# A change to a kernel

A Trainium2 kernel in raw Bass. Each change is traced through the code before it is run; then its result is given, and at the end why.

## The inputs

From the reference program:

~~~python
D_MODEL = 1024
BATCH = 1
SEQ = 256
DEPTH = 1
DEC_BATCH = 1
DEC_SEQ = 32
PAST_LEN = 256
CHUNK = 64
EPS = 1e-6
D_POOL = D_MODEL // 2
POOL_WINDOWS = (2, 4, 8, 16)
POOL_GROUPS = len(POOL_WINDOWS)
POOL_GW = D_POOL // POOL_GROUPS
POOL_OUT_GW = D_MODEL // POOL_GROUPS
POOL_PAD = max(POOL_WINDOWS) - 1
D_CONV = D_MODEL // 2
CONV_WIDTH = 31
CONV_PAD = CONV_WIDTH - 1
N_EXPERTS = 32
TOP_K = 4
D_FF = D_MODEL
SWIGLU_LIMIT = 7.0
SWIGLU_ALPHA = 1.702
D_IN = D_POOL + 2 * D_CONV
kernel_name = "hybrid_pool_conformer_moe_stream_step"
_drawn_inputs = setup_inputs
def setup_inputs(seed: int = 0) -> dict:
    key = jax.random.key(seed)
    ks = jax.random.split(key, 32)
    f32 = jnp.float32
    def nrm(k, shape, scale):
        return jax.random.normal(k, shape, f32) * scale
    D = D_MODEL
    return {
        "x_prompt": nrm(ks[0], (BATCH, SEQ, D), 1.0),
        "x_sample": nrm(ks[1], (DEC_BATCH, DEC_SEQ, D), 1.0),
        "state_pool": nrm(ks[2], (DEPTH, DEC_BATCH, POOL_PAD, D_POOL), 1.0),
        "state_conv": nrm(ks[3], (DEPTH, DEC_BATCH, CONV_PAD, D_CONV), 1.0),
        "c_prompt": nrm(ks[4], (BATCH, D), 1.0),
        "c_sample": nrm(ks[5], (DEC_BATCH, D), 1.0),
        "norm1_g": 1.0 + nrm(ks[6], (DEPTH, D), 0.02),
        "norm2_g": 1.0 + nrm(ks[7], (DEPTH, D), 0.02),
        "final_g": 1.0 + nrm(ks[8], (D,), 0.02),
        "w_ada": nrm(ks[9], (DEPTH, D, 6 * D), 0.3 * D ** -0.5),
        "b_ada": nrm(ks[10], (DEPTH, 6 * D), 0.02),
        "w_in": nrm(ks[11], (DEPTH, D, D_IN), D ** -0.5),
        "pool_w": nrm(ks[12], (DEPTH, POOL_GROUPS, POOL_GW, POOL_OUT_GW), POOL_GW ** -0.5),
        "pool_scale": 1.0 + nrm(ks[13], (DEPTH, D), 0.02),
        "conv_dw": nrm(ks[14], (DEPTH, CONV_WIDTH, D_CONV), CONV_WIDTH ** -0.5),
        "conv_b": nrm(ks[15], (DEPTH, D_CONV), 0.02),
        "conv_ln_g": 1.0 + nrm(ks[16], (DEPTH, D_CONV), 0.02),
        "conv_ln_b": nrm(ks[17], (DEPTH, D_CONV), 0.02),
        "conv_w_out": nrm(ks[18], (DEPTH, D_CONV, D), D_CONV ** -0.5),
        "gate_w": nrm(ks[19], (DEPTH, D, 2 * D), D ** -0.5),
        "gate_b": nrm(ks[20], (DEPTH, 2 * D), 0.02),
        "w_out": nrm(ks[21], (DEPTH, D, D), D ** -0.5),
        "router_w": nrm(ks[22], (DEPTH, D, N_EXPERTS), D ** -0.5),
        "router_b": nrm(ks[23], (DEPTH, N_EXPERTS), 0.01),
        "exp_w_gate": nrm(ks[24], (DEPTH, N_EXPERTS, D, D_FF), D ** -0.5),
        "exp_b_gate": nrm(ks[25], (DEPTH, N_EXPERTS, D_FF), 0.01),
        "exp_w_up": nrm(ks[26], (DEPTH, N_EXPERTS, D, D_FF), D ** -0.5),
        "exp_b_up": nrm(ks[27], (DEPTH, N_EXPERTS, D_FF), 0.01),
        "exp_w_down": nrm(ks[28], (DEPTH, N_EXPERTS, D_FF, D), D_FF ** -0.5),
        "exp_b_down": nrm(ks[29], (DEPTH, N_EXPERTS, D), 0.01),
    }
def setup_inputs(seed=0):
    import zlib
    import numpy as np
    out = dict(_drawn_inputs(seed))
    spreads = {}
    factors = {'state_pool': 3.946,
     'norm2_g': 4.665,
     'final_g': 8.887,
     'pool_scale': 7.116,
     'conv_b': 8.0,
     'conv_ln_g': 8.0,
     'conv_ln_b': 8.0,
     'gate_b': 8.0,
     'router_b': 4.356,
     'exp_b_gate': 31.609,
     'exp_b_up': 32.96,
     'exp_b_down': 64.0}
    for name, (base, spread) in spreads.items():
        noise = np.random.default_rng([zlib.crc32(name.encode()), seed]).standard_normal(out[name].shape)
        drawn = base * np.exp(spread * noise) if base else spread * noise
        out[name] = __import__('jax').numpy.asarray(drawn.astype(out[name].dtype))
    for name, factor in factors.items():
        out[name] = (out[name] * factor).astype(out[name].dtype)
    return out
~~~

## The kernel

This version passes the check below. Parts that the changes do not touch are left out, as marked.

~~~python
from contextlib import ExitStack
import concourse.bass as bass
from concourse import mybir
F32 = mybir.dt.float32
I32 = mybir.dt.int32
ALU = mybir.AluOpType
ACT = mybir.ActivationFunctionType
AX = mybir.AxisListType.X
P = 128
D = 1024
KD = D // P
NP_TOK, NS_TOK = 256, 32
TOK = NP_TOK + NS_TOK
TT = 3
ROWS = [P, P, NS_TOK]
EPS = 1e-6
WINDOWS = (2, 4, 8, 16)
POOL_PAD = max(WINDOWS) - 1
WIDTH = 31
CONV_PAD = WIDTH - 1
DC = D // 2
CT = DC // P
E = 32
TOPK = 4
LIMIT = 7.0
FAR = 3.4028234e38
ALPHA = 1.702
SLOTS = 64
MAX_ITEMS_E = -(-TOK // SLOTS)
MAX_ITEMS = E + TOPK * TOK // SLOTS
N_TAB = MAX_ITEMS + 2
HALF = 512
PSEG = [(POOL_PAD, 0, NP_TOK), (2 * POOL_PAD + NP_TOK, NP_TOK, NS_TOK)]
CSEG = [(CONV_PAD, 0, NP_TOK), (2 * CONV_PAD + NP_TOK, NP_TOK, NS_TOK)]
PEXT = TOK + 2 * POOL_PAD
CEXT = TOK + 2 * CONV_PAD
CW = CEXT - CONV_PAD
RING = 12
SLOT = 2 * D
PIECES = 12
FRONT = ([("ada", 0, k) for k in range(KD)] + [("in", c, 0) for c in (4, 2, 5, 3, 0, 1)]
         + [piece for c in range(8) for piece in (("gate", c, 0), ("ada", 1 + c // 4, 2 * c % 8), ("ada", 1 + c // 4, 2 * c % 8 + 1))]
         + [("pool", 0, 0)] + [("conv", h, 0) for h in range(2)] + [("out", q, h) for q in range(2) for h in range(2)])
N_FRONT = len(FRONT)
F_END = -(-N_FRONT // RING) * RING
USES = [len([f for f in range(N_FRONT) if f % RING == s]) for s in range(RING)]
CONV_SPLIT = 18
STATES_AT, MEAN_AT, VAR_AT = (1, 2), 5, 7
WO_BANK = (5, 6, 4, 5)
ACC_BANK = (4, 7, 6, 5, 4, 7)
BC_BANK = (None, 4, 7)
C_N1, C_GB, C_PS, C_CB, C_LG, C_LB, N_COLS = 0, 8, 24, 32, 36, 40, 44
def build(nc, x_prompt, x_sample, state_pool, state_conv, c_prompt, c_sample, norm1_g, norm2_g, final_g,
          w_ada, b_ada, w_in, pool_w, pool_scale, conv_dw, conv_b, conv_ln_g, conv_ln_b, conv_w_out,
          gate_w, gate_b, w_out, router_w, router_b, exp_w_gate, exp_b_gate, exp_w_up, exp_b_up,
          exp_w_down, exp_b_down, y_prompt, y_sample, new_pool_p, new_conv_p, new_pool_s, new_conv_s):
    with ExitStack() as ctx:
        def sb(name, shape, dt=F32):
            return ctx.enter_context(nc.sbuf_tensor(name, shape, dt))
        def sem(name):
            return ctx.enter_context(nc.semaphore(name))
        ring = sb("ring", [P, RING, SLOT])
        x = sb("x", [P, TT, D])
        h2 = sb("h2", [P, TT, D])
        ident = sb("ident", [P, P])
        before = sb("before", [P, P])
        ones = sb("ones", [P, P])
        slot_no = sb("slot_no", [P, 2, SLOTS])
        pick = sb("pick", [P, 2, P])
        ada_sel = sb("ada_sel", [12, 12, 32])
        bada = sb("bada", [12, HALF])
        n2rows = sb("n2rows", [64, HALF])
        stage = sb("stage", [N_COLS, P])
        c_stage = sb("c_stage", [2 * KD, P])
        c_cols = sb("c_cols", [P, 2 * KD])
# ... lines 76 to 91 left out
        base = sb("base", [P, 2, E + 1])
# ... lines 93 to 99 left out
        def view(start, *shape):
            n = 1
            for s in shape:
                n *= s
            a = arena[:, start:start + n]
            if len(shape) == 2:
                a = a.rearrange("p (a b) -> p a b", b=shape[1])
            return a
# ... lines 108 to 114 left out
        rows = view(12276, 3, HALF)
# ... lines 116 to 122 left out
        g1b = view(0, 2, D)
        a2b = view(2304, 2, D)
        sh2b = view(4352, 2, D)
        g2b = view(9216, 2, D)
# ... lines 127 to 147 left out
        bank = [ctx.enter_context(nc.psum_tensor(f"bank{i}", [P, HALF], F32)) for i in range(8)]
# ... lines 149 to 158 left out
        n2_ld = sem("n2_ld")
# ... lines 160 to 164 left out
        const = sem("const")
# ... lines 166 to 180 left out
        ada_mm = sem("ada_mm")
        rows_ready = sem("rows_ready")
# ... lines 183 to 192 left out
        a2rows = sem("a2rows")
# ... lines 194 to 207 left out
        pm_mm = sem("pm_mm")
        pm_ev = sem("pm_ev")
        cm_mm = sem("cm_mm")
        cm_ev = sem("cm_ev")
        merged_ready = sem("merged_ready")
        h2_zero = sem("h2_zero")
        bc_mm = sem("bc_mm")
        bc_ev = sem("bc_ev")
        wo_mm = sem("wo_mm")
        wo_ev = sem("wo_ev")
        x2_ready = sem("x2_ready")
        ssq2 = sem("ssq2")
        sqrt_ready = sem("sqrt_ready")
        mean2 = sem("mean2")
# ... lines 222 to 259 left out
        scat_add = sem("scat_add")
        col_ready = sem("col_ready")
        ssq3 = sem("ssq3")
        sqrt3 = sem("sqrt3")
        y_ready = sem("y_ready")
        stored = sem("stored")
        wada_v = w_ada[0].rearrange("(k p) n -> k p n", p=P)
        win_v = w_in[0].rearrange("(k p) n -> p k n", p=P)
        gate_v = gate_w[0].rearrange("(k p) n -> p k n", p=P)
        poolw_v = pool_w[0].rearrange("g c o -> c g o")
        convw_v = conv_w_out[0].rearrange("(k p) n -> p k n", p=P)
        wout_v = w_out[0].rearrange("(k p) n -> p k n", p=P)
        wg_v = exp_w_gate[0].rearrange("e (k p) n -> e p k n", p=P)
# ... lines 273 to 287 left out
        def front_ready(eng, f):
            eng.wait_ge(slot_ld[f % RING], 16 * (f // RING + 1))
        first_of = {}
        for f, (kind, a, b) in enumerate(FRONT):
# ... lines 292 to 297 left out
        def turned(eng, t, half):
            eng.wait_ge(h2T_mm, 2 * t + 1 + half)
            if t < 2:
                src = bank[2 * t + half][:, :].rearrange("p (k n) -> p k n", n=P)
                dst = h2T[:, 4 * half:4 * half + 4, P * t:P * (t + 1)]
            else:
                src = bank[(7, 3)[half]][:, 0:4 * NS_TOK].rearrange("p (k n) -> p k n", n=NS_TOK)
                dst = h2T_s[:, 4 * half:4 * half + 4, :]
            if half == 0:
                nc.scalar.activation(dst, src, ACT.Copy).then_inc(h2T_ev[0], 1)
            else:
                nc.vector.tensor_copy(dst, src).then_inc(h2T_ev[1], 1)
        block = ctx.enter_context(nc.Block())
        @block.sync
        def _(sp):
            sp.dma_start(x[:, 0:2, :], x_prompt[0].rearrange("(t p) d -> p t d", p=P)).then_inc(x_ld, 16)
            sp.dma_start(x[0:NS_TOK, 2, :], x_sample[0]).then_inc(x_ld, 16)
            for f in range(N_FRONT):
                if f >= RING:
                    sp.wait_ge(piece_used, f - RING + 1)
                src, dst = front_piece(f)
                sp.dma_start(dst, src).then_inc(slot_ld[f % RING], 16)
            def expert(e, last_use):
                for i in range(PIECES):
                    sp.wait_ge(piece_used, last_use(i))
                    w = (wg_v, wu_v, wd_v)[i // 4]
                    sp.dma_start(ring[:, i, :].rearrange("p (k n) -> p k n", k=2),
                                 w[e][:, 2 * (i % 4):2 * (i % 4) + 2, :]).then_inc(slot_ld[i], 16)
            expert(0, lambda i: max(f for f in range(N_FRONT) if f % RING == i) + 1)
            sp.wait_ge(base_ready, 1)
            with sp.Fori(1, E) as e:
                at = sp.value_load(base_i[0:1, bass.ds(e, 1)], min_val=1, max_val=MAX_ITEMS)
                expert(e, lambda i: at * PIECES + (F_END - PIECES + i + 1))
            sp.dma_start(fgb, final_g.rearrange("(a d) -> a d", a=1).broadcast_to([P, D])).then_inc(fg_ld, 16)
            for t in range(TT):
                sp.wait_ge(y_ready, t + 1)
                dst = y_sample[0] if t == 2 else y_prompt[0, P * t:P * (t + 1), :]
                sp.dma_start(dst, ybuf[0:ROWS[t], t, :]).then_inc(stored, 16)
            sp.wait_ge(stored, 16 * (4 + TT))
        @block.gpsimd
        def _(pool):
            g = nc.gpsimd
            n = [0]
            def step(ins):
                n[0] += 1
                ins.then_inc(chain_p, 1)
                pool.wait_ge(chain_p, n[0])
            step(g.memset(ident[:, :], 0.0))
            g.affine_select(out=ident[:, :], in_=ident[:, :], compare_op=ALU.not_equal, fill=1.0, base=0,
                            pattern=[[-1, P]], channel_multiplier=1).then_inc(const, 1)
            g.memset(ones[:, :], 1.0).then_inc(const, 1)
            g.memset(cT[:, :, :], 0.0).then_inc(const, 1)
            step(g.memset(ada_sel[:, :, :], 0.0))
            g.affine_select(out=ada_sel[:, :, :], in_=ada_sel[:, :, :], compare_op=ALU.not_equal, fill=1.0,
                            base=0, pattern=[[-1, 12], [0, 32]], channel_multiplier=1).then_inc(const, 1)
            g.memset(up_ext[:, :, 0:POOL_PAD], 0.0).then_inc(const, 1)
            step(g.memset(before[:, :], 1.0))
            g.affine_select(out=before[:, :], in_=before[:, :], compare_op=ALU.is_gt, fill=0.0, base=0,
                            pattern=[[1, P]], channel_multiplier=-1).then_inc(const, 1)
            step(g.memset(pick[:, :, :], 0.0))
            for j in range(4):
                ins = g.affine_select(out=pick[:, :, :], in_=pick[:, :, :], compare_op=ALU.not_equal, fill=1.0,
                                      base=-32 * j, pattern=[[-1, 2], [0, P]], channel_multiplier=1)
                step(ins) if j < 3 else ins.then_inc(const, 1)
            step(g.iota(slot_i[:, :, :], pattern=[[0, 2], [1, SLOTS]], base=0, channel_multiplier=0))
            step(g.tensor_copy(slot_no[:, :, :], slot_i[:, :, :]))
            step(g.iota(part_i, pattern=[[0, SLOTS]], base=0, channel_multiplier=1))
            step(g.tensor_copy(part_no[:, :], part_i))
            for w in range(CT):
                step(g.tensor_scalar(invc[:, w, :], slot_no[:, 0, 0:16], 1.0, float(WINDOWS[w]), ALU.add, ALU.min))
            g.memset(dwc[:, :, :], 0.0).then_inc(const, 1)
            for w in range(CT):
                pool.wait_ge(pu_ready, w + 1)
# ... lines 371 to 405 left out
        def _(act):
            a = nc.scalar
            for at, src in ((0, c_prompt[0]), (KD, c_sample[0])):
                act.dma_start(c_stage[at:at + KD, :], src.rearrange("(k p) -> k p", p=P)).then_inc(c_ld, 16)
            small = [(C_N1, norm1_g[0], 8), (C_GB, gate_b[0], 16), (C_PS, pool_scale[0], 8), (C_CB, conv_b[0], 4),
                     (C_LG, conv_ln_g[0], 4), (C_LB, conv_ln_b[0], 4)]
            for at, src, k in small:
                act.dma_start(stage[at:at + k, :], src.rearrange("(k p) -> k p", p=P)).then_inc(cols_ld, 16)
            act.dma_start(bada[:, :], b_ada[0].rearrange("(k n) -> k n", n=HALF)).then_inc(ada_ld, 16)
            act.dma_start(dw_stage, conv_dw[0]).then_inc(dw_ld, 16)
            act.dma_start(pool_stage[0], state_pool[0, 0]).then_inc(st_ld, 16)
# ... lines 417 to 421 left out
            for j in range(2):
                for gg in range(2):
                    act.dma_start(n2rows[32 * j + gg:32 * j + gg + 1, :], n2[:, j, :]).then_inc(n2_ld, 16)
            act.dma_start(rw[:, :, :], router_w[0].rearrange("(k p) e -> p k e", p=P)).then_inc(router_ld, 16)
            act.dma_start(rb[:, :], router_b[0:1, :]).then_inc(router_ld, 16)
# ... lines 427 to 432 left out
            a.activation(stat[:, 4:7], stat[:, 8:11], ACT.Sqrt).then_inc(sqrt_ready, 1)
            act.wait_ge(ada_mm, 1)
            a.activation(rows[:, 0, :], bank[4][:, :], ACT.Copy).then_inc(rows_ready, 1)
            act.wait_ge(stT, 1)
            act.wait_ge(xn_ready, 3)
            act.wait_ge(xT, KD)
            a.activation(up_ext[:, :, NP_TOK + POOL_PAD:NP_TOK + 2 * POOL_PAD],
                         bank[6][:, 0:CT * 32].rearrange("p (c n) -> p c n", n=32)[:, :, 0:POOL_PAD],
                         ACT.Copy).then_inc(hist_ready, 1)
            a.activation(uc_ext[:, :, NP_TOK + CONV_PAD:NP_TOK + 2 * CONV_PAD],
                         bank[6][:, 128:128 + CT * 32].rearrange("p (c n) -> p c n", n=32)[:, :, 0:CONV_PAD],
                         ACT.Copy).then_inc(hist_ready, 1)
            for n in range(12):
                if n in (0, 1, 4, 5):
# ... lines 447 to 456 left out
            for n in range(2 * KD):
# ... lines 458 to 460 left out
                if n in STATES_AT:
                    for i in range(2 * (n - STATES_AT[0]), 2 * (n - STATES_AT[0]) + 2):
                        act.wait_ge(outT, i + 1)
                        a.activation(out_stage[i], bank[6 + i % 2][0:(POOL_PAD, CONV_PAD)[i // 2], :],
                                     ACT.Copy).then_inc(out_ev, 1)
                elif n == STATES_AT[1] + 1:
                    for i, dst in enumerate((new_pool_p, new_pool_s, new_conv_p, new_conv_s)):
                        act.wait_ge(out_ev, i + 1)
                        act.dma_start(dst[0, 0], out_stage[i]).then_inc(stored, 16)
                elif n == MEAN_AT:
                    act.wait_ge(mean_mm, 1)
                    act.wait_ge(u_ready, CT)
                    a.activation(ln_mean, bank[6][:, 0:CW], ACT.Copy, scale=1.0 / DC).then_inc(mean_ready, 1)
                    act.wait_ge(cen_ready, 1)
                    a.activation(tmp[:, :, :], yc[:, :, :], ACT.Square).then_inc(sq_ready, 1)
                elif n == VAR_AT:
                    act.wait_ge(chain_a, 1)
                    a.activation(ln_mean, ln_var, ACT.Sqrt).then_inc(std_ready, 1)
                elif n == VAR_AT + 1:
                    act.wait_ge(yn_ready, 1)
                    for c in range(CT):
                        a.activation(tmp[:, c, :], yc[:, c, :], ACT.Sigmoid, scale=cols[:, C_LG + c:C_LG + c + 1],
                                     bias=cols[:, C_LB + c:C_LB + c + 1]).then_inc(zsig_ready, 1)
            for b in (1, 2):
                act.wait_ge(ada_mm, b + 1)
                a.activation(rows[:, b, :], bank[4 + b - 1][:, :], ACT.Copy).then_inc(rows_ready, 1)
            def spread(b):
                for i in range(8):
                    j, gg = i % 4, i // 4
                    act.wait_ge(bc_mm, 8 * (b - 1) + i + 1)
                    if i == 0:
                        act.wait_ge(merged_ready, KD)
                    src = bank[j][:, :] if gg == 0 else bank[BC_BANK[b]][32 * j:32 * j + 32, :]
                    dst = ((g1b, sh2b) if b == 1 else (a2b, g2b))[j // 2]
                    a.activation(dst[0:(P, NS_TOK)[gg], gg, HALF * (j % 2):HALF * (j % 2 + 1)], src,
                                 ACT.Copy).then_inc(bc_ev, 1)
            spread(1)
            for t in range(TT):
                r = ROWS[t]
                for hh in range(2):
                    act.wait_ge(x2_ready, 2 * t + hh + 1)
                    a.activation(h2[0:r, t, HALF * hh:HALF * (hh + 1)], x[0:r, t, HALF * hh:HALF * (hh + 1)],
                                 ACT.Square, accum_out=stat[0:r, 12 + 3 * hh + t:13 + 3 * hh + t]).then_inc(ssq2, 1)
                act.wait_ge(mean2, 2 + t)
                a.activation(stat[:, 4 + t:5 + t], stat[:, 8 + t:9 + t], ACT.Sqrt).then_inc(sqrt_ready, 1)
                if t == 0:
                    spread(2)
                    act.wait_ge(stored, 64)
                turned(act, t, 0)
            act.dma_start(bd_rows, exp_b_down[0]).then_inc(bd_ld, 16)
            act.wait_ge(logit_mm, 1)
            for j, src in enumerate((exp_b_gate, exp_b_up)):
                act.dma_start(bias_table[:, j, :], src[0]).then_inc(bias_ld, 16)
            act.wait_ge(shifted, 1)
            a.activation(rt[:, 5, :, :], rt[:, 4, :, :], ACT.Exp).then_inc(exp_ready, 1)
            act.wait_ge(wT_mm, 1)
            a.activation(wT[0:E, :], bank[6][0:E, 0:TOK], ACT.Copy).then_inc(wT_ev, 1)
            act.wait_ge(xg_mm, 1)
            a.activation(xg, bank[0][:, :], ACT.Copy).then_inc(xg_ev, 1)
            for i in range(2 * TT):
                r = ROWS[i // 2]
                act.wait_ge(accb_mm, i + 1)
                a.activation(acc[0:r, i // 2, HALF * (i % 2):HALF * (i % 2 + 1)], bank[ACC_BANK[i]][0:r, :],
                             ACT.Copy).then_inc(acc_init, 1)
                if i == 1:
                    act.wait_ge(xgT_mm, 1)
                    a.activation(xgT, bank[1][:, :], ACT.Copy).then_inc(xgT_ev, 1)
            for free in (y_ev, ohwT_ev):
                act.sem_inc(free, 1)
            act.wait_ge(base_ready, 1)
            items = act.value_load(base_i[0:1, E:E + 1], min_val=E, max_val=MAX_ITEMS)
            with act.Fori(0, items) as n:
                act.wait_ge(gate_read, n + 2)
                a.activation(gsig, gmin, ACT.Sigmoid, scale=ALPHA).then_inc(gsig_ready, 1)
                act.wait_ge(xg_mm, n + 2)
                a.activation(xg, bank[0][:, :], ACT.Copy).then_inc(xg_ev, 1)
                act.wait_ge(xgT_mm, n + 2)
                a.activation(xgT, bank[1][:, :], ACT.Copy).then_inc(xgT_ev, 1)
                act.wait_ge(ohwT_mm, n + 2)
                a.activation(ohwT, bank[1][:, 0:TT * P], ACT.Copy).then_inc(ohwT_ev, 1)
                act.wait_ge(y_mm, n + 1)
                a.activation(ysb, bank[5][:, :], ACT.Copy).then_inc(y_ev, 1)
            for t in range(TT):
                r = ROWS[t]
# ... lines 545 to 550 left out
        def _(dve):
            v = nc.vector
            n = [0]
            def step(ins):
                n[0] += 1
                ins.then_inc(chain_v, 1)
                dve.wait_ge(chain_v, n[0])
            def rstd(sums, count):
                ins = v.tensor_scalar(stat[:, 8:11], sums, 1.0 / D, EPS, ALU.mult, ALU.add)
                ins.then_inc(mean2, 1)
                dve.wait_ge(sqrt_ready, count)
                step(v.reciprocal(stat[:, 4:7], stat[:, 4:7]))
            step(v.memset(stat[:, :], 0.0))
            v.memset(n2rows[:, :], 0.0).then_inc(zeroed, 1)
            dve.wait_ge(cT1, 1)
            v.tensor_copy(c_cols[:, :], bank[5][:, 0:2 * KD]).then_inc(c_cols_ready, 1)
            dve.wait_ge(csig_ready, 1)
            dve.wait_ge(c_cols_ready, 1)
            dve.wait_ge(const, 3)
            v.tensor_tensor(cT[:, :, 0:2], c_cols[:, :].rearrange("p (g k) -> p k g", g=2),
                            csig[:, :].rearrange("p (g k) -> p k g", g=2), ALU.mult).then_inc(cT_ready, 1)
            dve.wait_ge(ssq, TT)
            rstd(stat[:, 0:3], 1)
            for t in range(TT):
                r = ROWS[t]
                v.tensor_scalar(h2[0:r, t, :], x[0:r, t, :], stat[0:r, 4 + t:5 + t], None, ALU.mult).then_inc(xn_ready, 1)
            for k in range(KD):
                dve.wait_ge(xT, k + 1)
                v.tensor_copy(hT[:, k, :], bank[k % 4][:, 0:TOK]).then_inc(xT_ev, 1)
            dve.wait_ge(colT, 1)
            v.tensor_copy(cols[:, :], bank[5][:, 0:N_COLS]).then_inc(cols_ready, 1)
            dve.wait_ge(cols_ready, 1)
            v.memset(uc_ext[:, :, 0:CONV_PAD], 0.0).then_inc(hist0_ready, 1)
            dve.wait_ge(const, 8)
            v.reciprocal(invc[:, :, :], invc[:, :, :]).then_inc(mod_ready, 1)
            dve.wait_ge(modT, 1)
            modv = bank[7][:, :].rearrange("p (r j m) -> p j r m", r=4, m=32)
            four = "p (j r g) -> p j r g"
            step(v.tensor_copy(shc[:, :].rearrange(four, j=2, g=2), modv[:, 0:2, :, 0:2]))
            step(v.tensor_copy(scc[:, :].rearrange(four, j=2, g=2), modv[:, 2:4, :, 0:2]))
            for gg in range(2):
                s = scc[:, :].rearrange("p (k g) -> p g k", g=2)[:, gg, :]
                ins = v.scalar_tensor_tensor(out=s, in0=s, scalar=1.0, in1=cols[:, C_N1:C_N1 + KD],
                                             op0=ALU.add, op1=ALU.mult)
                step(ins) if gg == 0 else ins.then_inc(mod_ready, 1)
            dve.wait_ge(mod_ready, 2)
            dve.wait_ge(xT_ev, KD)
            for k in range(KD):
                for gg, (t0, m) in enumerate(((0, NP_TOK), (NP_TOK, NS_TOK))):
                    ins = v.tensor_scalar(hT[:, k, t0:t0 + m], hT[:, k, t0:t0 + m], scc[:, 2 * k + gg:2 * k + gg + 1],
                                          shc[:, 2 * k + gg:2 * k + gg + 1], ALU.mult, ALU.add)
                ins.then_inc(hT_ready, 1)
            dve.wait_ge(dwT, 1)
            dve.wait_ge(const, 8)
            v.tensor_copy(dwc[:, :, 0:WIDTH], bank[5][:, 0:CT * 32].rearrange("p (c n) -> p c n", n=32)[:, :, 0:WIDTH]) \
                .then_inc(dw_ready, 1)
            dve.wait_ge(hist_ready, 2)
            dve.wait_ge(hist0_ready, 1)
            steps = [0]
            def glu(tiles):
                for c in tiles:
                    m_in = c + 2 if c < 2 else c + 4
                    dve.wait_ge(in_mm, m_in + 1)
                    dve.wait_ge(sig_ready, c + 1)
                    for c0, t0, m in CSEG:
                        ins = v.tensor_tensor(uc_ext[:, c, c0:c0 + m], bank[m_in % 4][:, t0:t0 + m],
                                              sig_g[:, c, t0:t0 + m], ALU.mult)
                    ins.then_inc(u_ready, 1)
# ... lines 619 to 644 left out
            dve.wait_ge(var_mm, 1)
            v.tensor_scalar(ln_var, bank[7][:, 0:CW], 1.0 / DC, EPS, ALU.mult, ALU.add).then_inc(chain_a, 1)
            dve.wait_ge(std_ready, 1)
            step(v.reciprocal(ln_mean, ln_mean))
# ... lines 649 to 660 left out
                for (c0, t0, m) in ((0, 0, NP_TOK), (NP_TOK + CONV_PAD, NP_TOK, NS_TOK)):
                    ins = v.tensor_tensor(act_c[:, c, t0:t0 + m], yc[:, c, c0:c0 + m], tmp[:, c, c0:c0 + m], ALU.mult)
            ins.then_inc(act_c_ready, 1)
            dve.wait_ge(act_c_ready, 1)
            dve.wait_ge(out_ev, 4)
            v.memset(h2[:, 2, :], 0.0).then_inc(h2_zero, 1)
            dve.wait_ge(gate_ev, 2 * KD)
            for m in range(KD):
                dve.wait_ge(pm_mm, m + 1)
                v.scalar_tensor_tensor(out=merged[:, m, :], in0=bank[m % 4][:, 0:TOK],
                                       scalar=cols[:, C_PS + m:C_PS + m + 1], in1=gates[:, m, :],
                                       op0=ALU.mult, op1=ALU.mult).then_inc(pm_ev, 1)
            dve.wait_ge(pm_ev, KD)
            for m in range(KD):
                dve.wait_ge(cm_mm, m + 1)
                v.tensor_tensor(gates[:, KD + m, :], bank[m % 4][:, 0:TOK], gates[:, KD + m, :], ALU.mult).then_inc(cm_ev, 1)
                dve.wait_ge(cm_ev, m + 1)
                v.tensor_tensor(merged[:, m, :], merged[:, m, :], gates[:, KD + m, :], ALU.add).then_inc(merged_ready, 1)
            dve.wait_ge(rows_ready, 3)
            dve.wait_ge(n2_ld, 64)
            v.scalar_tensor_tensor(out=rows[0:64, 2, :], in0=rows[0:64, 2, :], scalar=1.0, in1=n2rows[:, :],
                                   op0=ALU.add, op1=ALU.mult).then_inc(a2rows, 1)
            dve.wait_ge(h2_zero, 1)
            for t in range(TT):
                r, gg = ROWS[t], t // 2
                for hh in range(2):
                    i = 2 * t + hh
                    cs = slice(HALF * hh, HALF * (hh + 1))
                    part = view(13812 + HALF * hh, HALF)[0:r, :]
                    src = bank[6][32 * hh:32 * hh + 32, :] if t == 2 else bank[WO_BANK[i]][:, :]
                    if i == 0:
                        dve.wait_ge(bc_ev, 8)
                    dve.wait_ge(wo_mm, i + 1)
                    v.tensor_tensor(part, src, g1b[0:r, gg, cs], ALU.mult).then_inc(wo_ev, 1)
                    dve.wait_ge(wo_ev, i + 1)
                    v.tensor_tensor(x[0:r, t, cs], x[0:r, t, cs], part, ALU.add).then_inc(x2_ready, 1)
                dve.wait_ge(ssq2, 2 * t + 2)
                step(v.tensor_tensor(stat[:, t:t + 1], stat[:, 12 + t:13 + t], stat[:, 15 + t:16 + t], ALU.add))
                v.tensor_scalar(stat[:, 8 + t:9 + t], stat[:, t:t + 1], 1.0 / D, EPS, ALU.mult, ALU.add).then_inc(mean2, 1)
                dve.wait_ge(sqrt_ready, 2 + t)
                step(v.reciprocal(stat[:, 4 + t:5 + t], stat[:, 4 + t:5 + t]))
                if t == 0:
                    dve.wait_ge(bc_ev, 10)
                elif t == 2:
                    dve.wait_ge(bc_ev, 14)
                step(v.scalar_tensor_tensor(out=h2[0:r, t, :], in0=x[0:r, t, :], scalar=stat[0:r, 4 + t:5 + t],
                                            in1=a2b[0:r, gg, :], op0=ALU.mult, op1=ALU.mult))
                v.tensor_tensor(h2[0:r, t, :], h2[0:r, t, :], sh2b[0:r, gg, :], ALU.add).then_inc(h2_ready, 1)
                if t == 0:
                    step(v.memset(logit[:, :, :], 0.0))
                    dve.wait_ge(stored, 64)
                turned(dve, t, 1)
            def wide(ap):
                return ap.broadcast_to([P, TT, E])
            dve.wait_ge(logit_mm, 1)
# ... lines 716 to 724 left out
            step(ins)
            v.tensor_tensor(rt[:, 7, :, :], rt[:, 0, :, :], logit[:, :, :], ALU.not_equal).then_inc(sel_ready, 1)
            dve.wait_ge(sel_ready, 1)
            dve.wait_ge(exp_ready, 1)
# ... lines 729 to 746 left out
            def one_hot():
                for t in range(TT):
                    ins = v.tensor_scalar(oh[:, t, :], slot_no[:, 0, :], item_col[:, 0, t:t + 1], None, ALU.is_equal)
                ins.then_inc(oh_ready, 1)
# ... lines 751 to 774 left out
            step(v.tensor_scalar(first[:, :], first[:, :], float(SLOTS), None, ALU.mult))
            v.tensor_scalar(mine[:, :], part_no[:, :], 0.0, None, ALU.is_equal).then_inc(mine_ready, 1)
            v.tensor_copy(owner_i[:, :], owner[0:1, :]).then_inc(owner_ready, 1)
            dve.wait_ge(owner_ready, 1)
            items = dve.value_load(base_i[0:1, E:E + 1], min_val=E, max_val=MAX_ITEMS)
            def add_back(tiles, count):
                dve.wait_ge(scat_mm, count)
                for t in tiles:
                    r = ROWS[t]
                    for hh in range(2):
                        cs = slice(HALF * hh, HALF * (hh + 1))
                        src = bank[5][32 * hh:32 * hh + 32, :] if t == 2 else bank[6 + hh][:, :]
                        ins = v.tensor_tensor(acc[0:r, t, cs], acc[0:r, t, cs], src, ALU.add)
                ins.then_inc(scat_add, 1)
            with dve.Fori(0, items) as n_e:
# ... lines 790 to 802 left out
                dve.wait_ge(gate_done, n_e + 1)
                v.tensor_scalar(gmin, bank[3][:, :], LIMIT, None, ALU.min).then_inc(gate_read, 1)
                add_back((0, 2), n_e * 2 + 1)
                dve.wait_ge(gsig_ready, n_e + 1)
# ... lines 807 to 813 left out
                v.scalar_tensor_tensor(out=acts, in0=ucl, scalar=1.0, in1=gsig,
                                       op0=ALU.add, op1=ALU.mult).then_inc(act_ready, 1)
                dve.wait_ge(actT_mm, n_e + 1)
                v.tensor_copy(actT, bank[2][:, :]).then_inc(actT_ev, 1)
                v.tensor_scalar(mine[:, :], part_no[:, :], owner[0:E, bass.ds(n_e + 1, 1)], None,
                                ALU.is_equal).then_inc(mine_ready, 1)
            add_back((0, 2), items * 2 + 1)
            add_back((1,), items * 2 + 2)
            dve.wait_ge(scat_add, items * 2 + 3)
            for t in range(TT):
                r = ROWS[t]
                step(v.tensor_tensor(acc[0:r, t, :], acc[0:r, t, :], g2b[0:r, t // 2, :], ALU.mult))
                v.tensor_tensor(acc[0:r, t, :], acc[0:r, t, :], x[0:r, t, :], ALU.add).then_inc(ssq3, 1)
            dve.wait_ge(ssq3, TT)
            dve.wait_ge(sqrt3, TT)
            rstd(stat[:, 20:23], 2 + TT)
# ... lines 830 to 835 left out
        def _(pe):
            mm, tr = nc.tensor.matmul, nc.tensor.transpose
            pe.wait_ge(const, 4)
            pe.wait_ge(c_ld, 32)
            tr(bank[5][:, 0:2 * KD], c_stage[:, :], ident[0:2 * KD, 0:2 * KD]).then_inc(cT1, 1)
            def modulation(b, out, ks, used_before=0):
                for k in ks:
                    f = ada_piece[(b, k)]
                    front_ready(pe, f)
                    for j in range(4):
                        ins = mm(out[32 * j:32 * j + 32, :], cT[:, k, :], ring[:, f % RING, HALF * j:HALF * (j + 1)],
                                 start=(k == 0), stop=(k == KD - 1), skip_group_check=True)
                        if k == ks[0] and j == 0 and used_before:
                            ins.then_inc(piece_used, used_before)
                    ins.then_inc(ada_mm if k == KD - 1 else piece_used, 1)
                    if k == KD - 3:
                        for j in range(4):
# ... lines 853 to 870 left out
            modulation(0, bank[4], range(6, KD))
            pe.wait_ge(rows_ready, 1)
            for r in range(4):
                ins = tr(bank[7][:, P * r:P * (r + 1)], rows[:, 0, P * r:P * (r + 1)], ident[:, :])
            ins.then_inc(modT, 1)
            pe.wait_ge(xT_ev, KD)
            for n in range(12):
# ... lines 878 to 880 left out
                if n >= 4:
                    m = n - 4
                    if m in (0, 1, 4, 5):
                        pe.wait_ge(sig_ready, (m if m < 2 else m - 2) + 1)
                    elif m < 8:
                        pe.wait_ge(u_ready, (m - 2 if m < 4 else m - 4) + 1)
                for k in range(KD):
                    if n == 0:
# ... lines 889 to 952 left out
            for m in range(KD):
# ... lines 954 to 958 left out
                mm(bank[m % 4][:, 0:TOK], w[:, m // 2, P * (m % 2):P * (m % 2 + 1)], pooled[:, m // 2, :],
                   start=True, stop=True).then_inc(pm_mm, 1)
            pe.wait_ge(act_c_ready, 1)
            for m in range(KD):
# ... lines 963 to 965 left out
                if m >= 4:
                    pe.wait_ge(cm_ev, m - 3)
                else:
                    pe.wait_ge(pm_ev, m + 5)
                for c in range(CT):
                    ins = mm(bank[m % 4][:, 0:TOK], w[:, c, P * (m % 4):P * (m % 4 + 1)], act_c[:, c, :],
                             start=(c == 0), stop=(c == CT - 1))
                    if c == 0 and m == 0:
                        ins.then_inc(piece_used, 2)
                    elif c == 0 and m == 4:
                        ins.then_inc(piece_used, 1)
                ins.then_inc(cm_mm, 1)
            def broadcast(b):
                for i in range(8):
                    j, gg = i % 4, i // 4
                    rt_ = slice(32 * j, 32 * j + 32)
                    if gg == 0:
                        out, m = bank[j][:, :], P
                        pe.wait_ge(cm_ev if b == 1 else bc_ev, (5 if b == 1 else 1) + j)
                    else:
                        out, m = bank[BC_BANK[b]][rt_, :], NS_TOK
                    mm(out, pick[rt_, gg, 0:m], rows[rt_, b, :], start=True, stop=True,
                       skip_group_check=True).then_inc(bc_mm, 1)
            pe.wait_ge(const, 8)
            pe.wait_ge(rows_ready, 3)
            broadcast(1)
            pe.wait_ge(merged_ready, KD)
            f = first_of[("out", 0)]
            for t in range(2):
                for hh in range(2):
                    i = 2 * t + hh
                    if t == 1 and hh == 0:
                        pe.wait_ge(bc_ev, 8)
                        pe.wait_ge(wo_ev, 1)
                    for k in range(KD):
                        if k % 4 == 0:
                            front_ready(pe, f + 2 * (k // 4) + hh)
                        w = front_piece(f + 2 * (k // 4) + hh)[1]
                        ins = mm(bank[WO_BANK[i]][:, :], merged[:, k, P * t:P * (t + 1)], w[:, k % 4, :],
                                 start=(k == 0), stop=(k == KD - 1))
                        if i == 0 and k == 0:
                            ins.then_inc(piece_used, 1)
                    ins.then_inc(wo_mm, 1)
                if t == 0:
                    pe.wait_ge(a2rows, 1)
                    broadcast(2)
            def turn(t):
                r = ROWS[t]
                pe.wait_ge(h2_ready, t + 1)
                pe.wait_ge(bc_ev, 16)
                for half in range(2):
                    for k in range(4 * half, 4 * half + 4):
                        out = bank[2 * t + half if t < 2 else (7, 3)[half]][:, r * (k % 4):r * (k % 4 + 1)]
                        ins = tr(out, h2[0:r, t, P * k:P * (k + 1)], ident[0:r, 0:r])
                        if t == 1 and k == 0:
                            ins.then_inc(piece_used, 2 + F_END - N_FRONT - 1)
                    ins.then_inc(h2T_mm, 1)
            def logits(t):
                r = ROWS[t]
                out = bank[4][0:r, E * t:E * (t + 1)]
                for half in range(2):
                    pe.wait_ge(h2T_ev[half], t + 1)
                for k in range(KD):
                    lhs = h2T[:, k, P * t:P * t + r] if t < 2 else h2T_s[:, k, :]
                    mm(out, lhs, rw[:, k, :], start=(k == 0), stop=False)
                return mm(out, ones[0:1, 0:r], rb[:, :], start=False, stop=True)
# ... lines 1032 to 1063 left out
            ins.then_inc(wT_mm, 1)
            def gather(n_next, before_used=None):
                pe.wait_ge(oh_ready, n_next + 1)
                if not isinstance(n_next, int):
                    pe.wait_ge(xg_ev, n_next)
                for t in range(TT):
                    for hh in range(2):
                        ins = mm(bank[0][64 * hh:64 * hh + 64, :], oh[:, t, :],
                                 h2[:, t, HALF * hh:HALF * (hh + 1)], start=(t == 0), stop=(t == TT - 1),
                                 skip_group_check=True)
                        if t == 0 and hh == 0 and before_used:
                            ins.then_inc(before_used, 1)
                ins.then_inc(xg_mm, 1)
            def turn_tokens(n_next):
                pe.wait_ge(xg_ev, n_next + 1)
                for j in range(4):
                    ins = tr(bank[1][:, P * j:P * (j + 1)], xg[:, P * j:P * (j + 1)], ident[:, :])
                ins.then_inc(xgT_mm, 1)
            def product(out, lhs, n_i, c0, done, mid=None):
                for k in range(KD):
                    s = c0 + k // 2
# ... lines 1085 to 1093 left out
                    if k == 3 and mid:
                        mid()
                ins.then_inc(done, 1)
            def bias(out, row, before_used=None):
                for hh in range(2):
                    ins = mm(out[64 * hh:64 * hh + 64, :], mine[:, :],
                             bias_table[:, row, HALF * hh:HALF * (hh + 1)], start=True, stop=False, skip_group_check=True)
                    if hh == 0 and before_used:
                        ins.then_inc(before_used, 1)
            def half_of(buf, k):
                return buf[:, P * (k % 4) + 64 * (k // 4):P * (k % 4) + 64 * (k // 4) + 64]
            def scatter(tiles, group, before_used=None):
                if not isinstance(group, int):
                    pe.wait_ge(scat_add, group + 1)
                for t in tiles:
                    for hh in range(2):
                        out = bank[5][32 * hh:32 * hh + 32, :] if t == 2 else bank[6 + hh][:, :]
                        ins = mm(out, ohwT[64 * hh:64 * hh + 64, P * t:P * t + ROWS[t]],
                                 ysb[64 * hh:64 * hh + 64, :], start=True, stop=True, skip_group_check=True)
                        if hh == 0 and t == tiles[0] and before_used:
                            ins.then_inc(before_used, 1)
                ins.then_inc(scat_mm, 1)
# ... lines 1116 to 1153 left out
                def turn_ohw():
                    pe.wait_ge(ohw_ready, n + 1)
                    pe.wait_ge(xgT_ev, n + 2)
                    for t in range(TT):
                        ins = tr(bank[1][:, P * t:P * (t + 1)], ohw[:, t, :], ident[:, :])
                    ins.then_inc(ohwT_mm, 1)
# ... lines 1160 to 1164 left out
_INS = ["x_prompt", "x_sample", "state_pool", "state_conv", "c_prompt", "c_sample", "norm1_g", "norm2_g", "final_g",
# ... lines 1166 to 1168 left out
_OUTS = [(1, 256, 1024), (1, 32, 1024), (1, 1, 15, 512), (1, 1, 30, 512), (1, 1, 15, 512), (1, 1, 30, 512)]
def kernel(**inputs):
# ... lines 1171 to 1176 left out
    for name in _INS:
        a = _np.ascontiguousarray(inputs[name])
        arrays[f"in_{name}"] = a
        args.append(nc.dram_tensor(f"in_{name}", a.shape, _mybir.dt.from_np(a.dtype), kind="ExternalInput").ap())
    for i, shape in enumerate(_OUTS):
        args.append(nc.dram_tensor(f"out_{i}", shape, _mybir.dt.float32, kind="ExternalOutput").ap())
# ... lines 1183 to 1186 left out
~~~

## The check

Each version is built for the chip and then run in the instruction-level simulator with its race detector on. The run must end, and the outputs must be finite and agree with the reference within bounds. A version can fail by a data race, a semaphore race, a deadlock, NaN or inf, wrong values, a read of memory that it has not written, or a refusal by the build. The simulator fills memory that was never written with NaN and refuses most reads of bytes that still belong to an earlier tile.

## Change 1, to the kernel above

~~~diff
--- before.py
+++ after.py
@@ -48,7 +48,6 @@
 STATES_AT, MEAN_AT, VAR_AT = (1, 2), 5, 7
 WO_BANK = (5, 6, 4, 5)
 ACC_BANK = (4, 7, 6, 5, 4, 7)
-BC_BANK = (None, 4, 7)
 C_N1, C_GB, C_PS, C_CB, C_LG, C_LB, N_COLS = 0, 8, 24, 32, 36, 40, 44
 def build(nc, x_prompt, x_sample, state_pool, state_conv, c_prompt, c_sample, norm1_g, norm2_g, final_g,
           w_ada, b_ada, w_in, pool_w, pool_scale, conv_dw, conv_b, conv_ln_g, conv_ln_b, conv_w_out,
@@ -66,7 +65,6 @@
         before = sb("before", [P, P])
         ones = sb("ones", [P, P])
         slot_no = sb("slot_no", [P, 2, SLOTS])
-        pick = sb("pick", [P, 2, P])
         ada_sel = sb("ada_sel", [12, 12, 32])
         bada = sb("bada", [12, HALF])
         n2rows = sb("n2rows", [64, HALF])
@@ -211,8 +209,8 @@
         cm_ev = sem("cm_ev")
         merged_ready = sem("merged_ready")
         h2_zero = sem("h2_zero")
-        bc_mm = sem("bc_mm")
-        bc_ev = sem("bc_ev")
+        spread_ld = [sem("g1_ld"), sem("sh2_a2_ld"), sem("g2_ld")]
+        rows_out = sem("rows_out")
         wo_mm = sem("wo_mm")
         wo_ev = sem("wo_ev")
         x2_ready = sem("x2_ready")
@@ -263,6 +261,7 @@
         sqrt3 = sem("sqrt3")
         y_ready = sem("y_ready")
         stored = sem("stored")
+        mod_rows = nc.dram_tensor("mod_rows", (2, 2, 2 * D), F32, kind="Internal").ap()
         wada_v = w_ada[0].rearrange("(k p) n -> k p n", p=P)
         win_v = w_in[0].rearrange("(k p) n -> p k n", p=P)
         gate_v = gate_w[0].rearrange("(k p) n -> p k n", p=P)
@@ -354,11 +353,6 @@
             step(g.memset(before[:, :], 1.0))
             g.affine_select(out=before[:, :], in_=before[:, :], compare_op=ALU.is_gt, fill=0.0, base=0,
                             pattern=[[1, P]], channel_multiplier=-1).then_inc(const, 1)
-            step(g.memset(pick[:, :, :], 0.0))
-            for j in range(4):
-                ins = g.affine_select(out=pick[:, :, :], in_=pick[:, :, :], compare_op=ALU.not_equal, fill=1.0,
-                                      base=-32 * j, pattern=[[-1, 2], [0, P]], channel_multiplier=1)
-                step(ins) if j < 3 else ins.then_inc(const, 1)
             step(g.iota(slot_i[:, :, :], pattern=[[0, 2], [1, SLOTS]], base=0, channel_multiplier=0))
             step(g.tensor_copy(slot_no[:, :, :], slot_i[:, :, :]))
             step(g.iota(part_i, pattern=[[0, SLOTS]], base=0, channel_multiplier=1))
@@ -484,17 +478,23 @@
             for b in (1, 2):
                 act.wait_ge(ada_mm, b + 1)
                 a.activation(rows[:, b, :], bank[4 + b - 1][:, :], ACT.Copy).then_inc(rows_ready, 1)
-            def spread(b):
-                for i in range(8):
-                    j, gg = i % 4, i // 4
-                    act.wait_ge(bc_mm, 8 * (b - 1) + i + 1)
-                    if i == 0:
-                        act.wait_ge(merged_ready, KD)
-                    src = bank[j][:, :] if gg == 0 else bank[BC_BANK[b]][32 * j:32 * j + 32, :]
-                    dst = ((g1b, sh2b) if b == 1 else (a2b, g2b))[j // 2]
-                    a.activation(dst[0:(P, NS_TOK)[gg], gg, HALF * (j % 2):HALF * (j % 2 + 1)], src,
-                                 ACT.Copy).then_inc(bc_ev, 1)
-            spread(1)
+            act.wait_ge(rows_ready, 3)
+            for j in range(4):
+                act.dma_start(mod_rows[0][:, HALF * j:HALF * (j + 1)], rows[32 * j:32 * j + 2, 1, :]).then_inc(rows_out, 16)
+            act.wait_ge(a2rows, 1)
+            for j in range(4):
+                act.dma_start(mod_rows[1][:, HALF * j:HALF * (j + 1)], rows[32 * j:32 * j + 2, 2, :]).then_inc(rows_out, 16)
+            act.wait_ge(rows_out, 16 * 4)
+            act.wait_ge(merged_ready, KD)
+            def spread(buf, b, at, done):
+                for gg, r in ((0, P), (1, NS_TOK)):
+                    act.dma_start(buf[0:r, gg, :], mod_rows[b][gg:gg + 1, D * at:D * (at + 1)].broadcast_to([r, D])) \
+                        .then_inc(done, 16)
+            spread(g1b, 0, 0, spread_ld[0])
+            spread(sh2b, 0, 1, spread_ld[1])
+            act.wait_ge(rows_out, 16 * 8)
+            spread(a2b, 1, 0, spread_ld[1])
+            spread(g2b, 1, 1, spread_ld[2])
             for t in range(TT):
                 r = ROWS[t]
                 for hh in range(2):
@@ -504,7 +504,6 @@
                 act.wait_ge(mean2, 2 + t)
                 a.activation(stat[:, 4 + t:5 + t], stat[:, 8 + t:9 + t], ACT.Sqrt).then_inc(sqrt_ready, 1)
                 if t == 0:
-                    spread(2)
                     act.wait_ge(stored, 64)
                 turned(act, t, 0)
             act.dma_start(bd_rows, exp_b_down[0]).then_inc(bd_ld, 16)
@@ -581,7 +580,7 @@
             v.tensor_copy(cols[:, :], bank[5][:, 0:N_COLS]).then_inc(cols_ready, 1)
             dve.wait_ge(cols_ready, 1)
             v.memset(uc_ext[:, :, 0:CONV_PAD], 0.0).then_inc(hist0_ready, 1)
-            dve.wait_ge(const, 8)
+            dve.wait_ge(const, 7)
             v.reciprocal(invc[:, :, :], invc[:, :, :]).then_inc(mod_ready, 1)
             dve.wait_ge(modT, 1)
             modv = bank[7][:, :].rearrange("p (r j m) -> p j r m", r=4, m=32)
@@ -601,7 +600,7 @@
                                           shc[:, 2 * k + gg:2 * k + gg + 1], ALU.mult, ALU.add)
                 ins.then_inc(hT_ready, 1)
             dve.wait_ge(dwT, 1)
-            dve.wait_ge(const, 8)
+            dve.wait_ge(const, 7)
             v.tensor_copy(dwc[:, :, 0:WIDTH], bank[5][:, 0:CT * 32].rearrange("p (c n) -> p c n", n=32)[:, :, 0:WIDTH]) \
                 .then_inc(dw_ready, 1)
             dve.wait_ge(hist_ready, 2)
@@ -689,7 +688,7 @@
                     part = view(13812 + HALF * hh, HALF)[0:r, :]
                     src = bank[6][32 * hh:32 * hh + 32, :] if t == 2 else bank[WO_BANK[i]][:, :]
                     if i == 0:
-                        dve.wait_ge(bc_ev, 8)
+                        dve.wait_ge(spread_ld[0], 32)
                     dve.wait_ge(wo_mm, i + 1)
                     v.tensor_tensor(part, src, g1b[0:r, gg, cs], ALU.mult).then_inc(wo_ev, 1)
                     dve.wait_ge(wo_ev, i + 1)
@@ -700,9 +699,7 @@
                 dve.wait_ge(sqrt_ready, 2 + t)
                 step(v.reciprocal(stat[:, 4 + t:5 + t], stat[:, 4 + t:5 + t]))
                 if t == 0:
-                    dve.wait_ge(bc_ev, 10)
-                elif t == 2:
-                    dve.wait_ge(bc_ev, 14)
+                    dve.wait_ge(spread_ld[1], 64)
                 step(v.scalar_tensor_tensor(out=h2[0:r, t, :], in0=x[0:r, t, :], scalar=stat[0:r, 4 + t:5 + t],
                                             in1=a2b[0:r, gg, :], op0=ALU.mult, op1=ALU.mult))
                 v.tensor_tensor(h2[0:r, t, :], h2[0:r, t, :], sh2b[0:r, gg, :], ALU.add).then_inc(h2_ready, 1)
@@ -820,6 +817,7 @@
             add_back((0, 2), items * 2 + 1)
             add_back((1,), items * 2 + 2)
             dve.wait_ge(scat_add, items * 2 + 3)
+            dve.wait_ge(spread_ld[2], 32)
             for t in range(TT):
                 r = ROWS[t]
                 step(v.tensor_tensor(acc[0:r, t, :], acc[0:r, t, :], g2b[0:r, t // 2, :], ALU.mult))
@@ -975,27 +973,14 @@
                     elif c == 0 and m == 4:
                         ins.then_inc(piece_used, 1)
                 ins.then_inc(cm_mm, 1)
-            def broadcast(b):
-                for i in range(8):
-                    j, gg = i % 4, i // 4
-                    rt_ = slice(32 * j, 32 * j + 32)
-                    if gg == 0:
-                        out, m = bank[j][:, :], P
-                        pe.wait_ge(cm_ev if b == 1 else bc_ev, (5 if b == 1 else 1) + j)
-                    else:
-                        out, m = bank[BC_BANK[b]][rt_, :], NS_TOK
-                    mm(out, pick[rt_, gg, 0:m], rows[rt_, b, :], start=True, stop=True,
-                       skip_group_check=True).then_inc(bc_mm, 1)
-            pe.wait_ge(const, 8)
-            pe.wait_ge(rows_ready, 3)
-            broadcast(1)
             pe.wait_ge(merged_ready, KD)
             f = first_of[("out", 0)]
             for t in range(2):
                 for hh in range(2):
                     i = 2 * t + hh
-                    if t == 1 and hh == 0:
-                        pe.wait_ge(bc_ev, 8)
+                    if i == 0:
+                        pe.wait_ge(rows_ready, 3)
+                    elif i == 3:
                         pe.wait_ge(wo_ev, 1)
                     for k in range(KD):
                         if k % 4 == 0:
@@ -1006,13 +991,10 @@
                         if i == 0 and k == 0:
                             ins.then_inc(piece_used, 1)
                     ins.then_inc(wo_mm, 1)
-                if t == 0:
-                    pe.wait_ge(a2rows, 1)
-                    broadcast(2)
             def turn(t):
                 r = ROWS[t]
                 pe.wait_ge(h2_ready, t + 1)
-                pe.wait_ge(bc_ev, 16)
+                pe.wait_ge(cm_ev, KD)
                 for half in range(2):
                     for k in range(4 * half, 4 * half + 4):
                         out = bank[2 * t + half if t < 2 else (7, 3)[half]][:, r * (k % 4):r * (k % 4 + 1)]
~~~

### Trace

1. The diff, in order.
 - Constants and SBUF: `BC_BANK` and `pick` go.
 - Semaphores: `bc_mm` and `bc_ev` go; three `spread_ld` and one `rows_out` come in. A DRAM tensor `mod_rows` (2, 2, 2048) is added.
 - Pool: the `pick` memset and its selects go, with one `const` increment.
 - ACT: the PSUM copies in `spread` become eight DMAs from `rows` into `mod_rows`, then eight broadcast DMAs into `g1b`, `sh2b`, `a2b`, `g2b`. The call `spread(2)` at t == 0 goes.
 - DVE: two `const` waits go from 8 to 7; the `bc_ev` waits become `spread_ld` waits.
 - PE: both `broadcast` calls go, with waits on `const`, `rows_ready`, `bc_ev` and `a2rows`; `rows_ready` 3 moves to i == 0, `wo_ev` 1 to i == 3, and `turn` waits `cm_ev`.

2. Does `const` still reach the new figure at the right producer? Increments in Pool order are ident 1, ones 2, cT 3, ada_sel 4, up_ext 5, before 6, then `dwc` 7. The waits for 7 cover `dwc` and the earlier `invc` steps, as 8 did. The waits for 3 and 4 sit before the removed block and keep their meaning.

3. Are the bytes the right ones? The removed matmul selected row 32j+gg of `rows[rt_, b, :]`, with j//2 picking the destination. The new code sends `rows[32*j:32*j+2, 1, :]`, shape [2, 512], to `mod_rows[0][:, 512j:512j+512]`. Row gg, columns 0..1023, is j = 0, 1 (g1); columns 1024..2047 is j = 2, 3 (sh2). Plane 1 gives a2 and g2. `spread(g1b, 0, 0, ...)`, `spread(sh2b, 0, 1, ...)`, `spread(a2b, 1, 0, ...)` and `spread(g2b, 1, 1, ...)` match. The source [1, 1024] broadcast to [128, 1024] or [32, 1024] is a repeated DMA source, which has the same form as the `fgb` load.

4. Are the sources written before the first DMA? `act.wait_ge(rows_ready, 3)` covers ACT's own copies of `rows[:, 1, :]` and `rows[:, 2, :]`. DVE rewrites `rows[0:64, 2, :]` and increments `a2rows`; ACT waits for it before the second batch. The first batch reads only plane 1, which DVE leaves alone at that point.

5. Can ACT waiting on `a2rows` close a cycle? DVE reaches that line after `merged_ready` 8, `rows_ready` 3 and `n2_ld` 64. PE's pool and conv products need `act_c_ready`, `pm_ev` and `cm_ev`, all from DVE, and `gate_ev` precedes these lines on ACT. Nothing DVE needs there comes from ACT afterwards, so no cycle forms.

6. Do the broadcast destinations overlap live data? `g1b` is arena 0..2047, `a2b` 2304..4351, `sh2b` 4352..6399, `g2b` 9216..11263. `act.wait_ge(merged_ready, KD)` still precedes all of them, as it did the old spreads. `a2b` and `g2b` are now filled earlier relative to the first output products. PE's later `merged` reads already ran beside the old `spread(2)`, which PE's t = 1 products did not wait out. Some views are among the lines left out, so the remainder of this map is not checked.

7. PSUM after the removals. `WO_BANK` is (5, 6, 4, 5). ACT last reads bank 4 for b = 1 and bank 5 for b = 2; `rows_ready` 3 before i == 0 covers both. Bank 4 no longer holds broadcast rows, so i == 2 needs no `bc_ev`. At i == 3 bank 5 is reused, and `wo_ev` 1 says DVE has read it. `turn(0)` writes banks 0 and 1, last read under `cm_ev`, and now waits for 8. These places are ordered.

8. DVE consumers. `spread_ld[0]` 32 is both g1 transfers, the full total. `spread_ld[1]` 64 is all four of sh2 and a2, again the full total, and it covers gg = 1 for t = 2. `spread_ld[2]` 32 is both g2 transfers, taken before the last multiply. None of these is a partial count.

9. Now `rows_out`, run by hand. ACT issues four DMAs with `.then_inc(rows_out, 16)`, waits only for `a2rows`, and issues four more with the same semaphore. Only then comes `act.wait_ge(rows_out, 16 * 4)`. By that line eight DMAs have been issued, total 128. Does 64 mean the first four have landed?

10. A wait for `a2rows` says nothing about the first batch: DVE's `a2rows` does not read `rows_out`. So all eight may be in flight. The Trainium skill, on DMA, states that completion is not FIFO per issuing engine. It also warns that when DMAs in flight share a semaphore, a lower threshold can be filled by a later DMA's early completions.

11. The numbers make it worse. Each source has two partitions and the destination's slowest dimension is 2, so by the DMA page's rule for k at most 2 engines take part. On HWDGE the sequencer posts the other 14 at once. Eight issues can post 8 * 14 = 112 before any data lands, which is already above 64. The wait can therefore be met by the second batch's increments.

12. What follows the wait? `spread(g1b, 0, 0, ...)` and `spread(sh2b, 0, 1, ...)` read `mod_rows[0]` from DRAM. Does any other line order those reads behind the first four writes? `merged_ready` is DVE arithmetic and knows nothing of these transfers; being on the ACT queue does not order a DMA's read behind an earlier DMA's write. The line `act.wait_ge(rows_out, 16 * 8)` is a full total, but it stands after both spreads, so it protects only `mod_rows[1]`. In a typical run the first batch has probably landed long before `a2rows`, so values would likely be correct; the ambiguity of the count remains.

13. Weighing. The remaining changed places close with the lines quoted. The fault is the threshold of 64 on a semaphore with 128 possible and all eight increments outstanding, a wait that different increments can meet. It comes at the wait itself, before the unordered DRAM read of `mod_rows[0]` that results from it, so a semaphore race ranks above the data race. The forecast is that the race detector stops this version at `act.wait_ge(rows_out, 16 * 4)`.

Verdict before the run: it fails with a semaphore race (chance of passing: 15 in 100).

### Result

The version failed with a semaphore race.

~~~text
SemaphoreRace: Activation (I-573) waits for semaphore $179 rows_out >= 64, which can be met by Activation (I-563) (incremented it to 16), Activation (I-564) (incremented it to 32), Activation (I-565) (incremented it to 48), Activation (I-566) (incremented it to 64) and also by Activation (I-568) (incremented it to 80), Activation (I-569) (incremented it to 96), Activation (I-570) (incremented it to 112), Activation (I-571) (incremented it to 128): on hardware the wait may pass after either.
~~~

## Trying a fix

Steps 9 to 11 found it: I-573 is `act.wait_ge(rows_out, 16 * 4)`, I-563 to I-566 are the plane 0 stores, and I-568 to I-571 the plane 1 stores that take `rows_out` to 128. The 64 wait must precede the second batch's issue.

~~~diff
--- before.py
+++ after.py
@@ -482,8 +482,8 @@
             for j in range(4):
                 act.dma_start(mod_rows[0][:, HALF * j:HALF * (j + 1)], rows[32 * j:32 * j + 2, 1, :]).then_inc(rows_out, 16)
+            act.wait_ge(rows_out, 16 * 4)
             act.wait_ge(a2rows, 1)
             for j in range(4):
                 act.dma_start(mod_rows[1][:, HALF * j:HALF * (j + 1)], rows[32 * j:32 * j + 2, 2, :]).then_inc(rows_out, 16)
-            act.wait_ge(rows_out, 16 * 4)
             act.wait_ge(merged_ready, KD)
             def spread(buf, b, at, done):
~~~

At the moved wait only four increments exist, so 64 means that `mod_rows[0]` has landed; the later four are ordered after it, and 128 remains a full total. The stores depend on nothing after them, so no cycle forms. No count or space changes. The remaining risk is a second fault that the first hid, likely an arena overlap or an order in left-out lines that the removed `bc_ev` waits used to supply. Chance of passing: 83 in 100.

The patched version passed the check.

The run bears out the cause, and the forecast's likely second fault in left-out lines did not show; the patched version was not run on a chip. The patch cures the fault. "must precede the second batch's issue" is too strong: a separate semaphore for each batch would also do. Given up is the overlap of the plane 0 stores with the plane 1 stores. The printed lines show no other place to mend.

## Why change 1 failed

An increment that a wait did not count is safe when it is ordered after the wait or after the increments counted; the second batch's were neither. The Trainium skill's DMA page adds that DMAs in flight on one semaphore can meet a lower threshold early. Before the change no DMA carried these rows: PE and ACT passed them through PSUM, ordered by `bc_mm` and `bc_ev`.

A run on a chip could go wrong too: `spread(g1b, ...)` and `spread(sh2b, ...)` could read `mod_rows[0]` too early. That is not run here.

The trace in hindsight. Steps 9 to 11 decided it and hold. The result settles the doubt of step 9, whether 64 means the first four. The sequencer's immediate increments show the same: the first four stores alone give 4 * 14 = 56, below 64, and the second four lift that to 112. Step 6 rested on left-out arena views and said so. Step 12's "would likely be correct" is a guess, not run. The patched version waits for 64 before the second batch is issued, so it also orders step 12's read of `mod_rows[0]`.

To carry over. When DMAs of two batches count on one semaphore, check whether the second batch is ordered after the wait meant for the first, or after the first batch's own increments; if it is ordered after neither, that threshold does not identify the first batch.
